# A change to a kernel

A Trainium2 kernel in raw Bass. Each change is traced through the code before it is run; then its result is given, and at the end why.

## The inputs

From the reference program:

~~~python
D_MODEL = 2048
BATCH = 1
SEQ = 512
DEPTH = 1
DEC_BATCH = 8
DEC_SEQ = 8
PAST_LEN = 2048
PAGE_SIZE = 128
HEAD_DIM_A = 64
N_HEADS_A = D_MODEL // 128
N_KV_A = N_HEADS_A // 4
GROUP_A = N_HEADS_A // N_KV_A
WINDOW = 128
ATTN_BLOCK = 128
N_HEADS_R = 8
DK_R = D_MODEL // (4 * N_HEADS_R)
DV_R = 2 * DK_R
RET_CHUNK = 128
PEER_HEADS = 8
N_KEYS = 128
N_EXPERTS = N_KEYS * N_KEYS
PEER_TOPK = 16
D_KEY = 256
D_KEY_HALF = D_KEY // 2
PEER_BLOCK = 128
PLE_DIM = 256
ROPE_THETA = 10000.0
EPS = 1e-6
NEG_INF = -1e30
IN_SIZES = (N_HEADS_A * HEAD_DIM_A, N_KV_A * HEAD_DIM_A, N_KV_A * HEAD_DIM_A,
            N_HEADS_R * DK_R, N_HEADS_R * DK_R, N_HEADS_R * DV_R, N_HEADS_R * DV_R,
            D_MODEL, D_MODEL)
IN_COLS = sum(IN_SIZES)
kernel_name = "hybrid_swa_retention_peer_step"
_drawn_inputs = setup_inputs
def setup_inputs(seed: int = 0) -> dict:
    key = jax.random.key(seed)
    ks = jax.random.split(key, 24)
    f = jnp.float32
    nrm = lambda k, shape, s=1.0: jax.random.normal(k, shape, f) * s
    gain = lambda k, shape: 1.0 + 0.02 * jax.random.normal(k, shape, f)
    return {
        "x_prompt": nrm(ks[0], (BATCH, SEQ, D_MODEL)),
        "x_sample": nrm(ks[1], (DEC_BATCH, DEC_SEQ, D_MODEL)),
        "cache_k_win": nrm(ks[2], (DEPTH, DEC_BATCH, WINDOW, N_KV_A, HEAD_DIM_A)),
        "cache_v_win": nrm(ks[3], (DEPTH, DEC_BATCH, WINDOW, N_KV_A, HEAD_DIM_A)),
        "state_ret": nrm(ks[4], (DEPTH, DEC_BATCH, N_HEADS_R, DK_R, DV_R)),
        "p_prompt": nrm(ks[5], (DEPTH, BATCH, SEQ, PLE_DIM)),
        "p_sample": nrm(ks[6], (DEPTH, DEC_BATCH, DEC_SEQ, PLE_DIM)),
        "ln1": gain(ks[7], (DEPTH, D_MODEL)),
        "w_in": nrm(ks[8], (DEPTH, D_MODEL, IN_COLS), D_MODEL ** -0.5),
        "attn_sinks": nrm(ks[9], (DEPTH, N_HEADS_A), 0.5),
        "ln_ret": gain(ks[10], (DEPTH, N_HEADS_R * DV_R)),
        "w_branch_attn": nrm(ks[11], (DEPTH, N_HEADS_A * HEAD_DIM_A, D_MODEL), (N_HEADS_A * HEAD_DIM_A) ** -0.5),
        "w_branch_ret": nrm(ks[12], (DEPTH, N_HEADS_R * DV_R, D_MODEL), (N_HEADS_R * DV_R) ** -0.5),
        "w_out": nrm(ks[13], (DEPTH, D_MODEL, D_MODEL), D_MODEL ** -0.5),
        "ln2": gain(ks[14], (DEPTH, D_MODEL)),
        "w_peer_query": nrm(ks[15], (DEPTH, D_MODEL, PEER_HEADS * D_KEY), D_MODEL ** -0.5),
        "peer_sub_keys": nrm(ks[16], (DEPTH, 2, N_KEYS, D_KEY_HALF), D_KEY_HALF ** -0.5),
        "peer_u": nrm(ks[17], (DEPTH, N_EXPERTS, D_MODEL), D_MODEL ** -0.5),
        "peer_v": nrm(ks[18], (DEPTH, N_EXPERTS, D_MODEL), PEER_HEADS ** -0.5),
        "ln_ple": gain(ks[19], (DEPTH, D_MODEL)),
        "w_ple_gate": nrm(ks[20], (DEPTH, D_MODEL, D_MODEL), D_MODEL ** -0.5),
        "w_ple_proj": nrm(ks[21], (DEPTH, PLE_DIM, D_MODEL), PLE_DIM ** -0.5),
        "ln_final": gain(ks[22], (D_MODEL,)),
    }
def setup_inputs(seed=0):
    import zlib
    import numpy as np
    out = dict(_drawn_inputs(seed))
    spreads = {}
    factors = {'attn_sinks': 31.979, 'ln_ret': 11.412, 'ln_ple': 200.0, 'ln_final': 22.543, 'ln2': 9.599}
    for name, (base, spread) in spreads.items():
        noise = np.random.default_rng([zlib.crc32(name.encode()), seed]).standard_normal(out[name].shape)
        drawn = base * np.exp(spread * noise) if base else spread * noise
        out[name] = __import__('jax').numpy.asarray(drawn.astype(out[name].dtype))
    for name, factor in factors.items():
        out[name] = (out[name] * factor).astype(out[name].dtype)
    return out
~~~

## The kernel

This version passes the check below. Parts that the changes do not touch are left out, as marked.

~~~python
from contextlib import ExitStack, contextmanager
import numpy as np
import concourse.bass as bass
from concourse import mybir
F32 = mybir.dt.float32
F32R = mybir.dt.float32r
U32 = mybir.dt.uint32
ALU = mybir.AluOpType
ACT = mybir.ActivationFunctionType
AX = mybir.AxisListType
P = 128
D = 2048
KD = D // P
NP_TOK, NB_S, NS_S = 512, 8, 8
T = NP_TOK + NB_S * NS_S
# ... lines 16 to 20 left out
PH, NK, TOPK = 8, 128, 16
# ... lines 22 to 29 left out
N_SPILL = 40
# ... lines 31 to 33 left out
B_Q = B_O + KD * 2
B_U = B_Q + KD * 2
NCHUNK = NK
GRP = 4
NG = NCHUNK // GRP
GT = 32
NGT = T // GT
NPRE = NG
PRE = NPRE * GRP
TX = 64
TG = P + TX
XS = TX // NG
GR_X = 4 + XS
NK_G = GR_X * NG
TD = T - TG
ND = TD // GT
UA = 24
UG = 4 * ND
# ... lines 52 to 54 left out
NV = 8 * NG
SKIP = NV
SGRP = 2 * GRP
NS = NG // 2
# ... lines 59 to 64 stand in the diff
A_O = A_BR + 2 * KD
A_Q = A_O + KD
A_PG = A_Q + KD
R_IN, R_U = 0, N_SPILL
# ... lines 69 to 80 left out
        self.eng, self.sem, self.n, self.loops = eng, sem, 0, []
    def did(self, ins):
        ins.then_inc(self.sem, 1)
        self.n += 1
    def wait(self, back=0):
        v = self.n - back
        for reg, per in self.loops:
            v = reg * per + v
        self.eng.wait_ge(self.sem, v)
# ... lines 90 to 98 left out
def at_step(base, loops, scale=1):
    v = base
    for reg, per in loops:
        v = reg * (per * scale) + v
    return v
def halves(ap):
    return ap.rearrange("p (a b) -> p a b", a=2)
def build(nc, d, o):
    ctx = ExitStack()
    with ctx:
        base = (nc.sbuf_base + 63) // 64 * 64
        limit = base + nc.sbuf_bytes_remaining - 64
        def at(name, shape, dt, offset):
            size = 4
            for s in shape[1:]:
                size *= s
            assert offset % 4 == 0 and base + offset + size <= limit, (name, offset, size, limit - base)
            return nc.alloc_sbuf_tensor_at(name, shape, dt, offset=base + offset)
        def run(start, *items):
            out = []
            for name, shape, dt in items:
                out.append(at(name, shape, dt, start))
                size = 4
                for s in shape[1:]:
                    size *= s
                start += (size + 31) // 32 * 32
            return out, start
        TB = T * 4
        (raw, whi, wlo), e = run(0, ("w_raw", [P, 2, 8, P], F32), ("w_hi", [P, 2, 8, P], F32R),
                                 ("w_lo", [P, 2, 8, P], F32R))
        (ones, ident, iota, lns, ln_ret, sink_q, nsink_q, sink_r, nsink_r, sub_k, cdec, rms_m, rstd), e = run(
            e, ("ones", [P, P], F32), ("ident", [P, P], F32), ("iota", [P, P], F32),
            ("lns", [P, 4, KD], F32), ("ln_ret_c", [P, HR], F32), ("sink_q", [P, 8, 2], F32),
            ("nsink_q", [P, 8, 2], F32), ("sink_r", [P, 1], F32), ("nsink_r", [P, 1], F32),
            ("sub_k", [P, 2, NK], F32), ("cdec", [P, 2, 4], F32), ("rms_m", [P, T], F32), ("rstd", [P, T], F32))
        gsp = at("gsp", [P, 2, T], F32, e - 2 * TB)
        rA = e
        rX = rA
        rM = rA + KD * TB
# ... lines 138 to 153 left out
        (kb, vr_s), _ = run(rT, ("kb", [P, NB_S, P], F32), ("vr_s", [P, DVR], F32))
        (spill, stg), _ = run(rA + 34 * TB, ("spill", [P, 2, T], F32), ("stg", [P, 2, T], F32))
        (att, s_prompt, mkd), _ = run(
            rA + 36 * TB, ("att", [P, 2, 2, P], F32), ("s_prompt", [P, 4, P], F32), ("mkd", [P, HR, NB_S], F32))
# ... lines 158 to 161 left out
        (cross, intra, qs), _ = run(rZ, ("cross", [P, 4, 192], F32), ("intra", [P, HR, P], F32),
                                    ("qs", [P, NB_S, 2, 4 * NS_S], F32))
# ... lines 164 to 170 left out
        (ck, cv, mask_c), _ = run(rR, ("ck", [P, 2, 2, P], F32), ("cv", [P, 2, 256], F32), ("mask_c", [P, P], F32))
        s0 = [at(f"s0_{t}", [P, NB_S, P], F32, offset) for t, offset in enumerate((rK, rS, rS + 4096, rR))]
        (gn_sq, head_h), _ = run(rZ, ("gn_sq", [P, 2, T], F32), ("head_h", [P, HR, HR], F32))
# ... lines 174 to 180 left out
        (br_t,), _ = run(rZ, ("br_t", [P, 3, T], F32))
        (qf, work, tv, ti, wv, wi, comb, hot, bv, bi, bab, bf, gij, gmx), e = run(
            rM, ("qf", [P, 2, T], F32), ("work", [P, TT, NK], F32), ("tv", [P, TT, 16, TOPK], F32),
            ("ti", [P, TT, 16, TOPK], F32), ("wv", [P, TT, TOPK], F32), ("wi", [P, TT, TOPK], U32),
            ("comb", [P, PH, 256], F32), ("hot", [P, P, TOPK], F32), ("bv", [P, TT, PH, TOPK], F32), ("bi", [P, P], U32),
            ("bab", [P, 2, P], U32), ("bf", [P, 2, P], F32), ("gij", [P, TT, 3, P], F32),
            ("gmx", [P, TT, PH], F32))
        rT_I = rH - 2656
        assert e <= rT_I
        (row_i, act_i, g_sel, sel_x, tok, tok_x, part), e = run(
            rT_I, ("row_i", [P, NG, GR_X], U32), ("act_i", [P, NG, GR_X], U32), ("g_sel", [P, NG, GR_X], F32), ("sel_x", [P, TX], F32),
            ("tok", [P, 1], F32), ("tok_x", [P, 1], F32), ("part", [P, 1], F32))
        assert e <= rH
        (gij_t, oh_cur, oh_j), _ = run(
            rZ, ("gij_t", [P, T, 3], F32), ("oh_cur", [P, 2, GT, 3], F32), ("oh_j", [P, 2, 4, P], F32R))
        (g_st, oh_i, oh_hi), e = run(rM, ("g_st", [P, 2, NK, GT], F32), ("oh_i", [P, 2, 4, 2, P], F32R),
                                     ("oh_hi", [P, 2, GT], F32R))
        assert e <= rT_I
# ... lines 199 to 206 stand in the diff
            rH, ("v_raw", [P, 2, 8, P], F32), ("v_hi", [P, 2, 8, P], F32R), ("v_lo", [P, 2, 8, P], F32R),
            ("rows", [P, GR_X - 1, D], F32), ("acc", [P, D], F32))
        assert e <= rZ
# ... lines 210 to 216 stand in the diff
        v_block = v_rows.rearrange("(n k p) (j m c) -> n j m p k c", k=GRP, p=P, j=8, m=2)
        w_value = d["w"][W_V:W_V + NV].rearrange("(n j) p (m k c) -> n j m p k c", j=8, m=2, k=GRP)
        def v_place(b):
            return W_V + 16 * (b // 16) + 8 * (b % 2) + b % 16 // 2
        act_flat = d["asp"].rearrange("c p (t o) -> (c p t) o", o=1)
# ... lines 222 to 224 left out
        (proj, sg, rms2, rstd2), _ = run(rM, ("proj", [P, KD, T], F32), ("sg", [P, 2, T], F32),
                                         ("rms2", [P, T], F32), ("rstd2", [P, T], F32))
        p_hi = at("p_hi", [P, 2, T], F32R, rZ + 4 * TB)
        p_raw, p_lo = at("p_raw", [P, 2, T], F32, rR), at("p_lo", [P, 2, T], F32R, rR)
        PS = ctx.enter_context(nc.psum_tensor("PS", [P, 8, 512], F32))
# ... lines 230 to 245 left out
        S = {n: ctx.enter_context(nc.semaphore("s_" + n)) for n in names}
        s_raw = [S["raw0"], S["raw1"]]
        s_hi, s_lo, s_used, s_free_a, s_free_b = S["hi"], S["lo"], S["used"], S["free_a"], S["free_b"]
        block = ctx.enter_context(nc.Block())
        @block.sync
        def _(sp):
# ... lines 252 to 261 left out
            def gates_in(g):
                u = g % 2
                if g == G_PUT:
                    sp.wait_ge(S["g_ev"], 8 * ND + 2)
                    for q in range(2):
                        sp.wait_ge(S[f"gput{q}"], 16 * (ND // 2))
                if g >= G_PUT + 2:
                    sp.wait_ge(S["fuc"], GRP * (g - 1 - G_PUT))
# ... lines 270 to 272 left out
            def fused_in(g):
                if g:
# ... lines 275 to 290 stand in the diff
            loads(2, B_U + 2 * GATES_AT[0] + 2)
            for t in range(GATES_AT[0], NCHUNK - 1):
                for q in range(2):
                    load(B_U + 2 * t + 2 + q)
                if t in GATES_AT:
                    gates_in(G_PUT + GATES_AT.index(t))
                if t in FUSE_AT:
                    fused_in(FUSE_AT.index(t))
# ... lines 299 to 305 stand in the diff
            sp.wait_ge(s_used, B_PG)
            for b in range(2, 4):
                value_load(b)
# ... lines 309 to 327 stand in the diff
                sp.dma_start(raw[:, u].rearrange("p m c -> p (m c)"), d["w"][B_PG + SKIP + u]).then_inc(s_raw[u], 16)
            loads(B_PG + 2, N_BLOCKS, SKIP)
            for n in range(KD // 2):
                sp.wait_ge(S["yd"], 2 * n + 2)
                sp.dma_start(o["y"][:, 2 * n:2 * n + 2], x[:, 2 * n:2 * n + 2]).then_inc(S["out"], 16)
            sp.wait_ge(S["out"], 16 * (KD // 2))
            sp.wait_ge(S["win_out"], 32)
            sp.wait_ge(S["kv_out"], 32)
            sp.wait_ge(S["sp_out"], 16)
            for u in range(2):
                sp.wait_ge(S[f"spill{u}"], 16 * (N_SPILL // 2))
                sp.wait_ge(S["s0_out"], 64)
        @block.gpsimd
        def _(pool):
# ... lines 342 to 383 left out
            def gates(p):
# ... lines 385 to 432 left out
            for u in range(2):
                pool.wait_ge(S[f"spill{u}"], 16 * (N_SPILL // 2))
# ... lines 435 to 446 left out
            pool.dma_start(x[:], d["xT"]).then_inc(S["x_again"], 16)
            def split(b, loops=()):
# ... lines 449 to 463 stand in the diff
                with pool.Fori(0, n // 2) as i:
                    for u in range(2):
                        put(t0 + u, [i])
            puts(0, UA)
            with pool.Fori(0, ND // 2) as i:
                for u in range(2):
                    for c in range(4):
                        put(UA + 4 * u + c, [i], 4)
# ... lines 472 to 506 stand in the diff
            for g in range(NG):
                for i in range(GR_X):
                    if g < NG - 1:
# ... lines 510 to 512 left out
            def add_square(r, k):
# ... lines 514 to 516 left out
                nc.gpsimd.tensor_tensor(ss[:], ss[:], sq4[:, k % 4], ALU.add).then_inc(S["ssq"], 1)
# ... lines 518 to 522 left out
        def _(act):
            def split(b, loops=()):
                act.wait_ge(s_raw[b % 2], at_step(16 * (b // 2 + 1), loops, 8))
                if b >= 2:
                    act.wait_ge(s_used, at_step(b - 1, loops))
                nc.scalar.activation(whi[:, b % 2], raw[:, b % 2], ACT.Copy).then_inc(s_hi, 1)
# ... lines 529 to 743 left out
            def plain(t, loops=(), per=2):
                bl = [(r, 2 * per) for r in loops]
                split(B_U + 2 * t + 2, bl)
                split(B_U + 2 * t + 3, bl)
                gelu_out(t, [(r, per // 2) for r in loops])
# ... lines 749 to 764 left out
            with act.Fori(0, ND // 2 - 1) as i:
                for c in range(8):
                    plain(UA + 8 + c, [i], 8)
                    relay(i * 4 + c // 2, 6 + c % 2)
# ... lines 769 to 783 stand in the diff
                if b >= 4:
                    act.wait_ge(S["v_used"], at_step(b - 3, bl))
                elif b < 2:
                    act.wait_ge(s_used, B_PG - 1 + b)
                nc.scalar.activation(v_slot(b)[1], v_slot(b)[0], ACT.Copy).then_inc(S["v_hi"], 1)
            for t in range(UA + UG, NCHUNK - 1):
                plain(t)
                if t - UA - UG < len(late):
# ... lines 792 to 815 stand in the diff
                act.wait_ge(S["v_used"], NV - 3 + u)
                nc.scalar.activation(whi[:, u], raw[:, u], ACT.Copy).then_inc(s_hi, 1)
            def square(r, k):
# ... lines 819 to 823 left out
                    act.wait_ge(S["ssq"], (KD - 1) * r + max(k - 4, 0))
                    dst = sq4[:, k % 4]
# ... lines 826 to 832 stand in the diff
                    split(B_PG + 1 + (k + 1) // 4)
            split(B_PG + 6)
# ... lines 835 to 837 left out
            def sigmoid(t):
                act.wait_ge(s_free_b, N_SPILL + NCHUNK + t + 1)
                nc.scalar.activation(sg[:, t % 2], sg[:, t % 2], ACT.Sigmoid).then_inc(S["sgm"], 1)
            def squared_and_weighed(t):
# ... lines 842 to 844 left out
                nc.scalar.activation(x[:, t], x[:, t], ACT.Copy, scale=lns[:, 3, t:t + 1]).then_inc(S["xl"], 1)
# ... lines 846 to 858 left out
        def _(dve):
            ch = Chain(dve, S["chain"])
            v = nc.vector
            def split(b, loops=()):
                dve.wait_ge(s_hi, at_step(b + 1, loops))
                v.tensor_tensor(wlo[:, b % 2], raw[:, b % 2], whi[:, b % 2].bitcast(F32), ALU.subtract
                                ).then_inc(s_lo, 1)
# ... lines 866 to 1208 left out
            def add_output(j):
# ... lines 1210 to 1212 left out
                xt = halves(x[:, j])
# ... lines 1214 to 1235 left out
            def query(t, loops=()):
                bl, tl = [(r, 4) for r in loops], [(r, 2) for r in loops]
# ... lines 1238 to 1344 left out
                              ).then_inc(S["trf_g"], 1)
            dve.wait_ge(S["trf_g"], TT)
# ... lines 1347 to 1360 stand in the diff
            for r, tt, first in fix:
                ch.did(v.tensor_scalar(tok[r], part[r], float(first), None, ALU.add))
                ch.did(v.scalar_tensor_tensor(f_sel[r, :, 0:4], four(gij[r, tt, 1]), float(NK), four(gij[r, tt, 2]),
                                              ALU.mult, ALU.add))
            for r in parts:
# ... lines 1366 to 1376 stand in the diff
                u = b % 2
                if n == 0 and b >= 2:
                    dve.wait_ge(S[f"gput{u}"], at_step(16 * (b // 2), [(r, 16) for r in loops]))
                both = PS[:, 2 * (n % 2):2 * (n % 2) + 2].rearrange("p b (q r i) -> p (b q) i r", q=2, r=2)
                v.tensor_reduce(g_st[:, u, :, 4 * n:4 * n + 4].rearrange("p i q -> p q i"), both, axis=AX.X,
                                op=ALU.add).then_inc(S["g_ev"], 1)
            def one_hots(b, loops=()):
# ... lines 1384 to 1391 left out
                for n in range(8):
                    dve.wait_ge(S["g_mm"], at_step(8 * b + n + 1, l8))
# ... lines 1394 to 1409 left out
            dve.sem_inc(S["g_ev"], 2)
# ... lines 1411 to 1415 left out
            for n in (6, 7):
                dve.wait_ge(S["g_mm"], 8 * ND + n - 5)
                gate_out(ND - 1, n)
            dve.wait_ge(S["oh"], TD // 4)
# ... lines 1420 to 1452 stand in the diff
            turns = [(s, i) for s in range(NS)
                     for i in ((7, 8, 9, 10, 11, 12, 13) if s == 0 else
                               (1, 2, 3, 4, 5, 6, 7, 8, 9, 10, 11, 12, 13) if s < 6 else
                               (1, 2, 3, 4, 5, 6, 8, 9, 10, 11, 12, 13))]
# ... lines 1457 to 1462 stand in the diff
                        for m in range(2):
                            if m == 0:
# ... lines 1465 to 1472 stand in the diff
                    if not last or i < 13:
                        value_low(16 * s + i + 3)
                    if (s, i) in turns:
                        n = turns.index((s, i))
                        if n % GR_X == 0:
                            picked(n // GR_X)
                        axpy(n)
                    if last and i == 13:
                        dve.wait_ge(S["p"], 16)
                        for q in range(2):
# ... lines 1483 to 1505 stand in the diff
                    v.tensor_tensor(xt, xt, src[:, :, c], ALU.add).then_inc(S["gx"], 1)
            def projected(n):
                q, m = n // 4, n % 4
                if m < 3:
                    dve.wait_ge(S["vt"], 8 * NS + 3 * q + m + 1)
# ... lines 1511 to 1513 left out
            def low_part(k):
                dve.wait_ge(S["hhi"], 4 * KD + k + 1)
                v.scalar_tensor_tensor(h_lo[:, k], x[:, k], lns[:, 2, k:k + 1], h_hi[:, k].bitcast(F32), ALU.mult,
                                       ALU.subtract).then_inc(S["h_done"], 1)
            def root(r):
# ... lines 1519 to 1522 left out
                    split(B_PG + 7)
                dve.wait_ge(S["rt"], 3 if r == 2 else 5)
# ... lines 1525 to 1534 stand in the diff
                    low_part((n - 3) // 2)
                if n in (5, 9, 13):
# ... lines 1537 to 1543 left out
            def ple(t, loops=(), more=True):
                bl, tl = [(r, 4) for r in loops], [(r, 2) for r in loops]
                more = more and (t > 0 or loops)
                if more:
                    split(B_PG + 6 + 2 * t, bl)
                dve.wait_ge(s_used, at_step(B_PG + 6 + 2 * t, bl))
                v.tensor_tensor(halves(sg[:, t % 2]), ring_b(t), halves(rstd2[:]), ALU.mult).then_inc(s_free_b, 1)
                if more:
                    split(B_PG + 7 + 2 * t, bl)
                dve.wait_ge(S["sgm"], at_step(t + 1, tl))
# ... lines 1554 to 1567 left out
        def _(pe):
            mm = nc.tensor.matmul
            def tile(dst, w, slot_k, xh, xl, ks, first, last, at=0):
                slot, m, kt = slot_k
                wh = whi[:, slot].rearrange("p (m k) c -> p m k c", k=kt)
                wl = wlo[:, slot].rearrange("p (m k) c -> p m k c", k=kt)
# ... lines 1574 to 1908 left out
            def query(t, loops=()):
                pe.wait_ge(s_free_a, at_step(A_Q + t - 1, [(r, 2) for r in loops]))
                if t == 0:
                    for s in range(2):
                        pe.wait_ge(s_lo, B_Q + s + 1)
                        for k in range(8):
                            pe.wait_ge(S["h_done"], 2 * KD + 8 * s + k + 1)
                            ins = tile(ring_a(0), None, (s, 0, 8), h_hi, h_lo, [8 * s + k], s + k == 0, s * k == 7,
                                       at=k)
# ... lines 1918 to 1941 left out
            def plain(t, loops=()):
                pe.wait_ge(s_free_b, at_step(N_SPILL + t - 1, [(r, 2) for r in loops]))
                full_tile(ring_b(t), B_U + 2 * t, h_hi, h_lo, [(r, 4) for r in loops], None if t or loops else 3 * KD)
# ... lines 1945 to 1962 left out
            with pe.Fori(0, UG // 2) as i:
                for c in range(2):
                    t = UA + c
                    pe.wait_ge(s_free_b, i * 2 + (N_SPILL + t - 1))
                    for s in range(2):
                        pe.wait_ge(s_lo, i * 4 + (B_U + 2 * t + s + 1))
                        for k in range(8):
                            ins = tile(ring_b(t), None, (s, 0, 8), h_hi, h_lo, [8 * s + k], s + k == 0, s * k == 7,
                                       at=k)
# ... lines 1972 to 1977 left out
                            pe.wait_ge(S["g_ev"], i * 4 + (n + 1))
                            for q in range(4):
# ... lines 1980 to 1990 stand in the diff
                        pe.wait_ge(S["v_free"], at_step(KD * s + 2 * j - 6, tl))
                    elif j == 2:
                        pe.wait_ge(s_free_b, N_SPILL + NCHUNK)
                    for k in range(SGRP):
                        b = 16 * s + 2 * j + k // GRP
                        if k % GRP == 0:
                            pe.wait_ge(S["v_lo"], at_step(b + 1, bl))
                        if j == 0:
                            pe.wait_ge(S["a_rdy"], at_step(SGRP * s + k + 1, [(r, SGRP * n) for r, n in loops]))
# ... lines 2000 to 2018 stand in the diff
                    ins = pe.transpose(PS[:, 4 + q, f * P:(f + 1) * P], acc[:, (4 * q + f) * P:(4 * q + f + 1) * P],
                                       ident[:])
                ins.then_inc(S["gx_t"], 1)
            for f in range(KD):
                ins = mm(PS[:, 2 + f * TX // 512, f * TX % 512:f * TX % 512 + TX], acc_x[:, f * P:(f + 1) * P], sel_x[:], start=True, stop=True)
            ins.then_inc(S["gx_t"], 1)
# ... lines 2025 to 2030 left out
            for q in range(4):
                pe.wait_ge(s_lo, B_PG + q + 1)
# ... lines 2033 to 2039 stand in the diff
            pe.wait_ge(s_free_a, A_PG + KD)
            pe.wait_ge(S["ssq"], 3 * (KD - 1))
            summed(ss[:])
            full_tile(ring_b(1), B_PG + 6, h_hi, h_lo)
            with pe.Fori(1, KD // 2) as i:
                for u in range(2):
                    pe.wait_ge(s_free_b, i * 2 + (N_SPILL + NCHUNK + u - 1))
# ... lines 2047 to 2098 left out
def kernel(**inputs):
# ... lines 2100 to 2118 left out
    def feature_major(a, b, k):
        both = np.concatenate([a.reshape(-1, k * P), b.reshape(-1, k * P)])
# ... lines 2121 to 2142 left out
    d["asp"] = nc.dram_tensor("act_scr", (PRE, P, T), F32, kind="Internal").ap()
    d["g_scr"] = nc.dram_tensor("gate_scr", (NGT, P, NK, GT), F32, kind="Internal").ap()
# ... lines 2145 to 2157 left out
~~~

## The check

Each version is built for the chip and then run in the instruction-level simulator with its race detector on. The run must end, and the outputs must be finite and agree with the reference within bounds. A version can fail by a data race, a semaphore race, a deadlock, NaN or inf, wrong values, a read of memory that it has not written, or a refusal by the build. The simulator fills memory that was never written with NaN and refuses most reads of bytes that still belong to an earlier tile.

## Change 1, to the kernel above

~~~diff
--- before.py
+++ after.py
@@ -59,6 +59,10 @@
 NVT = KD * NS
 G_PUT = (UA + UG) // GRP + 1
 T_PUT = GRP * G_PUT
+TY = 32
+TN = TD - TY
+SY = 12
+Y_AT = [SGRP * SY + 2 + 3 * n // 4 for n in range(TY)]
 FUSE_AT = [T_PUT - 2 + round(2.7 * g) for g in range(G_PUT)]
 GATES_AT = [T_PUT - 3] + [GRP * g - 3 for g in range(G_PUT + 1, NG)]
 A_IN, A_BR = 0, N_FEAT
@@ -199,8 +203,8 @@
         (a_hi, a_lo, acc_x, row_x), e = run(rM, ("a_hi", [P, SGRP, TD], F32R), ("a_lo", [P, SGRP, TD], F32R),
                                             ("acc_x", [P, D], F32), ("row_x", [P, D], F32))
         assert e <= rT_I
-        (fu_a, fu_g, gates), e = run(rM + (2 * SGRP - 1) * TD * 4, ("fu_a", [P, GRP, TD], F32),
-                                     ("fu_g", [P, ND, GRP, GT], F32), ("gates", [P, 2, ND, GRP, GT], F32))
+        (fu_a, fu_g, gates), e = run(rM + (2 * SGRP - 1) * TD * 4, ("fu_a", [P, GRP, TN], F32),
+                                     ("fu_g", [P, ND - 1, GRP, GT], F32), ("gates", [P, 2, ND, GRP, GT], F32))
         assert e <= rT_I
         (gl,), _ = run(rZ, ("gl", [P, 2, GRP, TD], F32))
         (raw2, whi2, wlo2, rows, acc), e = run(
@@ -210,7 +214,14 @@
         rE = rZ + 7 * TB
         assert rZ + 2 * GRP * TD * 4 <= rE
         (a_el, a_sel), _ = run(rE, ("a_el", [P, NK_G], F32), ("a_sel", [P, NK_G], F32))
-        (f_one, f_sel), _ = run(rE, ("f_one", [P, P], F32), ("f_sel", [P, NG, GR_X], F32))
+        (f_one, f_sel), e = run(rE, ("f_one", [P, P], F32), ("f_sel", [P, NG, GR_X], F32))
+        assert e <= rE + 2 * NK_G * 4
+        (row_iy, act_iy, g_y, a_el_y, a_sel_y, sel_y, f_y, tok_y), _ = run(
+            rE + 2 * NK_G * 4, ("row_iy", [P, TY], U32), ("act_iy", [P, TY], U32), ("g_y", [P, TY], F32),
+            ("a_el_y", [P, TY], F32), ("a_sel_y", [P, TY], F32), ("sel_y", [P, TY], F32), ("f_y", [P, 2, TY], F32),
+            ("tok_y", [P, 1], F32))
+        rows_y = at("rows_y", [P, 2, D], F32, rM)
+        sum_y = at("sum_y", [P, D], F32, rM + 2 * SGRP * TD * 4 + D * 4)
         def row_buf(i):
             return rows[:, i] if i < GR_X - 1 else row_x[:]
         v_rows = nc.dram_tensor("v_rows", (NK * NK, D), F32, kind="Internal").ap()
@@ -275,16 +286,17 @@
                     sp.wait_ge(S["fst"], 16 * g)
                 for q in range(2):
                     sp.wait_ge(S[f"asp{q}"], 16 * (2 * g + 2))
-                sp.dma_start(fu_a[:], d["asp"][GRP * g:GRP * (g + 1), :, 0:TD].rearrange("c p t -> p c t")
+                sp.dma_start(fu_a[:], d["asp"][GRP * g:GRP * (g + 1), :, 0:TN].rearrange("c p t -> p c t")
                               ).then_inc(S["fgl"], 16)
                 sp.dma_start(fu_g[:].rearrange("p b i t -> p b (i t)"),
-                              d["g_scr"][0:ND, :, GRP * g:GRP * (g + 1)].rearrange("b j i t -> j b (i t)")
+                              d["g_scr"][0:ND - 1, :, GRP * g:GRP * (g + 1)].rearrange("b j i t -> j b (i t)")
                               ).then_inc(S["fgl"], 16)
             def load(b):
                 sp.wait_ge(s_lo, b - 1)
                 sp.dma_start(raw[:, b % 2].rearrange("p m c -> p (m c)"), d["w"][b]).then_inc(s_raw[b % 2], 16)
-            def gated_inputs(g, u, loops=()):
-                sp.dma_start(gl[:, u], d["asp"][bass.ds(at_step(GRP * g, [(r, SGRP * n) for r, n in loops]), GRP), :, 0:TD]
+            def gated_inputs(g, u, loops=(), w=TD):
+                sp.dma_start(gl[:, u, :, 0:w],
+                             d["asp"][bass.ds(at_step(GRP * g, [(r, SGRP * n) for r, n in loops]), GRP), :, 0:w]
                              .rearrange("c p t -> p c t")).then_inc(S[f"gl{u}"], 16)
             for u in range(2):
                 sp.dma_start(raw[:, u].rearrange("p m c -> p (m c)"), d["w"][u]).then_inc(s_raw[u], 16)
@@ -299,7 +311,7 @@
                 if t == NCHUNK - 5:
                     sp.wait_ge(S["fst"], 16 * 2)
                     for g in range(2):
-                        gated_inputs(g, g)
+                        gated_inputs(g, g, w=TN)
             for b in range(2):
                 sp.wait_ge(s_lo, B_PG + b - 1)
                 value_load(b)
@@ -309,19 +321,21 @@
             sp.wait_ge(S["fst"], 16 * G_PUT)
             for u in range(2):
                 sp.wait_ge(S[f"asp{u}"], 16 * (PRE // 2))
-            def values(s, loops=(), more=True):
+            def values(s, loops=(), more=True, w=TD):
                 bl = [(r, 16 * n) for r, n in loops]
                 for i in range(16):
                     if more and i in (2, 6):
                         u = i // 4
                         sp.wait_ge(S["a_rdy"], at_step(SGRP * s + GRP * (u + 1), [(r, SGRP * n) for r, n in loops]))
-                        gated_inputs(2 * s + 2 + u, u, loops)
+                        gated_inputs(2 * s + 2 + u, u, loops, w)
                     b = 16 * s + i + 4
                     if more or i < 12:
                         sp.wait_ge(S["v_lo"], at_step(b - 3, bl))
                         value_load(b, loops)
-            with sp.Fori(0, NS - 1) as i:
-                values(0, [(i, 1)])
+            with sp.Fori(0, SY - 1) as i:
+                values(0, [(i, 1)], w=TN)
+            with sp.Fori(0, NS - SY) as i:
+                values(SY - 1, [(i, 1)])
             values(NS - 1, more=False)
             for u in range(2):
                 sp.wait_ge(S["v_lo"], NV - 3 + u)
@@ -449,15 +463,12 @@
                 pool.wait_ge(s_hi, at_step(b + 1, loops))
                 nc.gpsimd.tensor_tensor(wlo[:, b % 2], raw[:, b % 2], whi[:, b % 2].bitcast(F32), ALU.subtract
                                         ).then_inc(s_lo, 1)
-            def put(t, loops=(), per=1, more=True, gated=False):
+            def put(t, loops=(), per=1, more=True):
                 bl, tl = [(r, 4 * per) for r in loops], [(r, 2 * per) for r in loops]
                 if more:
                     split(B_U + 2 * t + 2, bl)
                     split(B_U + 2 * t + 3, bl)
-                if gated:
-                    pool.wait_ge(S["fuc"], at_step(t - T_PUT + 1, tl))
-                else:
-                    pool.wait_ge(s_free_b, at_step(N_SPILL + t + 1, tl))
+                pool.wait_ge(s_free_b, at_step(N_SPILL + t + 1, tl))
                 pool.dma_start(d["asp"][at_step(t, tl)], gsp[:, t % 2]).then_inc(S[f"asp{t % 2}"], 16)
             pool.wait_ge(s_lo, B_U + 2)
             def puts(t0, n):
@@ -472,35 +483,56 @@
                     pool.wait_ge(S["g_ev"], i * 16 + (8 * u + 10))
                     pool.dma_start(d["g_scr"][i * 2 + u], g_st[:, u]).then_inc(S[f"gput{u}"], 16)
             puts(UA + UG, T_PUT - UA - UG)
-            with pool.Fori(0, (NCHUNK - 2 - T_PUT) // 2) as i:
-                for u in range(2):
-                    put(T_PUT + u, [i], gated=True)
-            put(NCHUNK - 2, gated=True)
-            put(NCHUNK - 1, more=False, gated=True)
+            def put_gated(t):
+                pool.wait_ge(S["fuc"], t - T_PUT + 1)
+                pool.dma_start(d["asp"][t], gsp[:, t % 2]).then_inc(S[f"asp{t % 2}"], 16)
+            def pick_y(n):
+                pool.indirect_dma_start(a_el_y[:, n:n + 1], None, act_flat,
+                                        bass.IndirectOffsetOnAxis(ap=act_iy[:, n].unsqueeze(1), axis=0)
+                                        ).then_inc(S[f"el{2 * n // TY}"], 16)
+            def row_y(n):
+                if n >= 2:
+                    pool.wait_ge(S["axpy"], n - 1)
+                pool.indirect_dma_start(rows_y[:, n % 2], None, v_rows,
+                                        bass.IndirectOffsetOnAxis(ap=row_iy[:, n].unsqueeze(1), axis=0)
+                                        ).then_inc(S[f"row{n % 2}"], 16)
+            for t in range(T_PUT, NCHUNK):
+                put_gated(t)
+                if t == SGRP * SY:
+                    pool.wait_ge(S["index"], 1)
+                    for u in range(2):
+                        pool.wait_ge(S[f"asp{u}"], 16 * SGRP * SY // 2)
+                    pool.wait_ge(S["relaid"], 32 * NV)
+                q = t - SGRP * SY
+                if 0 <= q < 6:
+                    for n in range(8 * q, 8 * q + 8) if q < 2 else range(4 * q + 8, 4 * q + 12):
+                        pick_y(n)
+                for n in range(TY):
+                    if Y_AT[n] == t + 1:
+                        row_y(n)
             def pick(n):
                 pool.indirect_dma_start(a_el[:, n:n + 1], None, act_flat,
                                         bass.IndirectOffsetOnAxis(ap=act_i[:, n // GR_X, n % GR_X].unsqueeze(1), axis=0)
                                         ).then_inc(S[f"el{n // GR_X % 2}"], 16)
             def row(n):
                 if n >= GR_X:
-                    pool.wait_ge(S["axpy"], n - GR_X + 3)
+                    pool.wait_ge(S["axpy"], TY + n - GR_X + 3)
                 pool.indirect_dma_start(row_buf(n % GR_X), None, v_rows,
                                         bass.IndirectOffsetOnAxis(ap=row_i[:, n // GR_X, n % GR_X].unsqueeze(1), axis=0)
                                         ).then_inc(S[f"row{n % GR_X}"], 16)
-            pool.wait_ge(S["index"], 1)
             pool.wait_ge(s_used, B_PG)
             nc.gpsimd.memset(acc[:], 0.0).then_inc(S["axpy"], 1)
             for u in range(2):
                 pool.wait_ge(S[f"asp{u}"], 16 * (PRE // 2))
             for n in range(GR_X):
                 pick(n)
-            pool.wait_ge(S["relaid"], 32 * NV)
             for n in range(GR_X - 1):
                 row(n)
             pool.dma_start(p_raw[:], d["pT"]).then_inc(S["p"], 16)
             pool.wait_ge(S["fst"], 16 * G_PUT)
             pool.wait_ge(S["fuc"], NCHUNK - GRP - T_PUT)
             nc.gpsimd.memset(acc_x[:], 0.0).then_inc(S["axpy"], 1)
+            pool.wait_ge(S["gx_t"], 1)
             row(GR_X - 1)
             for n in range(GR_X, 2 * GR_X):
                 pick(n)
@@ -769,15 +801,15 @@
             late = [(n, j) for n in range(4 * (ND // 2 - 1), N_FEAT) for j in (6, 7)]
             def fused_out(g):
                 act.wait_ge(S["fuz"], GRP * (g + 1))
-                act.dma_start(d["asp"][GRP * g:GRP * (g + 1), :, 0:TD].rearrange("c p t -> p c t"), fu_a[:]
+                act.dma_start(d["asp"][GRP * g:GRP * (g + 1), :, 0:TN].rearrange("c p t -> p c t"), fu_a[:]
                               ).then_inc(S["fst"], 16)
-            def high(c, loops=(), turn=False):
+            def high(c, loops=(), turn=False, w=TD):
                 g, k = c // GRP, c % SGRP
                 if turn:
                     act.wait_ge(S["v_used"], at_step(16 * (c // SGRP) - 1 + k // GRP, [(r, 16 * n) for r, n in loops]))
                 if k % GRP == 0:
                     act.wait_ge(S[f"gl{g % 2}"], at_step(16 * (g // 2 + 1), [(r, 16 * n) for r, n in loops]))
-                nc.scalar.activation(a_hi[:, k], gl[:, g % 2, k % GRP], ACT.Copy).then_inc(S["ahi"], 1)
+                nc.scalar.activation(a_hi[:, k, 0:w], gl[:, g % 2, k % GRP, 0:w], ACT.Copy).then_inc(S["ahi"], 1)
             def value_high(b, loops=()):
                 bl = [(r, 16 * n) for r, n in loops]
                 act.wait_ge(S[f"v_raw{b % 4}"], at_step(16 * (b // 4 + 1), [(r, 4 * n) for r, n in loops], 16))
@@ -792,24 +824,28 @@
                     relay(*late[t - UA - UG])
                 if t - 1 in FUSE_AT:
                     fused_out(FUSE_AT.index(t - 1))
+                if t == NCHUNK - 5:
+                    act.wait_ge(S["axpy"], TY)
                 if t >= NCHUNK - 5:
                     for c in range(2 * (t - NCHUNK + 5), 2 * (t - NCHUNK + 5) + 2):
-                        high(c)
+                        high(c, w=TN)
             value_high(0)
             act.wait_ge(s_used, B_PG)
             gelu_out(NCHUNK - 1)
             value_high(1)
             value_high(2)
-            def values(s, loops=(), more=True):
+            def values(s, loops=(), more=True, w=TD):
                 for i in range(16):
                     if more or i < 13:
                         value_high(16 * s + i + 3, loops)
                     if more and i >= 14:
                         for k in range(GRP):
-                            high(SGRP * (s + 1) + GRP * (i - 14) + k, loops, True)
-            values(0)
-            with act.Fori(0, NS - 2) as i:
-                values(1, [(i, 1)])
+                            high(SGRP * (s + 1) + GRP * (i - 14) + k, loops, True, w)
+            values(0, w=TN)
+            with act.Fori(0, SY - 2) as i:
+                values(1, [(i, 1)], w=TN)
+            with act.Fori(0, NS - SY) as i:
+                values(SY - 1, [(i, 1)])
             values(NS - 1, more=False)
             for u in range(2):
                 act.wait_ge(s_raw[u], 16 * (B_PG // 2 + 1))
@@ -826,7 +862,7 @@
                 nc.scalar.activation(dst, x[:, k], ACT.Square).then_inc(S["sqd"], 1)
             for k in range(KD):
                 if k == 0:
-                    act.wait_ge(S["gx"], 9)
+                    act.wait_ge(S["gx"], 11)
                 nc.scalar.activation(h_hi[:, k], x[:, k], ACT.Copy, scale=lns[:, 2, k:k + 1]).then_inc(S["hhi"], 1)
                 square(2, k)
                 if k in (4, 8, 12, 15):
@@ -1347,14 +1383,19 @@
             fix = ((slice(0, 64), 4, NP_TOK), (slice(64, P), 3, NP_TOK - P))
             parts = [slice(TX * q, TX * q + TX) for q in range(P // TX)]
             src_x = slice(TD % P, TD % P + TX)
+            quarters = [slice(TY * q, TY * q + TY) for q in range(4)]
+            src_y = slice(TN % P, TN % P + TY)
             each = lambda ap: ap.rearrange("p (a b) -> p a b", b=XS)
             four = lambda ap: ap.rearrange("p (a b) -> p a b", b=4)
             ch.did(v.tensor_tensor(f_one[:], iota[:], ident[:], ALU.mult))
             ch.did(v.tensor_reduce(sel_x[:], ident[:].rearrange("p (e t) -> p t e", t=TX), AX.X, ALU.add))
+            ch.did(v.tensor_reduce(sel_y[:], ident[:].rearrange("p (e t) -> p t e", t=TY), AX.X, ALU.add))
             for r, tt, first in fix:
                 ch.did(v.tensor_copy(g_sel[r, :, 0:4], four(gij[r, tt, 0])))
             for r in parts:
                 ch.did(v.tensor_copy(g_sel[r, :, 4:], each(gij[src_x, TD // P, 0, r])))
+            for r in quarters:
+                ch.did(v.tensor_copy(g_y[r], gij[src_y, TN // P, 0, r]))
             ch.wait()
             ch.did(v.tensor_reduce(part[:], f_one[:], AX.X, ALU.add))
             ch.wait()
@@ -1366,11 +1407,23 @@
                 ch.did(v.tensor_scalar(tok_x[r], part[r], float(TD - r.start), None, ALU.add))
                 ch.did(v.scalar_tensor_tensor(f_sel[r, :, 4:], each(gij[src_x, TD // P, 1, r]), float(NK),
                                               each(gij[src_x, TD // P, 2, r]), ALU.mult, ALU.add))
+            for r in quarters:
+                ch.did(v.tensor_scalar(tok_y[r], part[r], float(TN - r.start), None, ALU.add))
+                ch.did(v.scalar_tensor_tensor(f_y[r, 0], gij[src_y, TN // P, 1, r], float(NK),
+                                              gij[src_y, TN // P, 2, r], ALU.mult, ALU.add))
             ch.wait()
             ch.did(v.tensor_copy(row_i[:], f_sel[:]))
+            ch.did(v.tensor_copy(row_iy[:], f_y[:, 0]))
+            ch.did(v.tensor_scalar(f_y[:, 1], f_y[:, 0], float(SGRP * SY * P), None, ALU.is_lt))
             ch.wait()
+            ch.did(v.tensor_tensor(f_y[:, 0], f_y[:, 0], f_y[:, 1], ALU.mult))
+            ch.did(v.tensor_tensor(g_y[:], g_y[:], f_y[:, 1], ALU.mult))
+            ch.wait()
+            ch.did(v.tensor_scalar(f_y[:, 0], f_y[:, 0], float(T), tok_y[:], ALU.mult, ALU.add))
             ch.did(v.tensor_scalar(f_sel[:, :, 0:4], f_sel[:, :, 0:4], float(T), tok[:], ALU.mult, ALU.add))
             ch.did(v.tensor_scalar(f_sel[:, :, 4:], f_sel[:, :, 4:], float(T), tok_x[:], ALU.mult, ALU.add))
+            ch.wait()
+            ch.did(v.tensor_copy(act_iy[:], f_y[:, 0]))
             ch.wait()
             v.tensor_copy(act_i[:], f_sel[:]).then_inc(S["index"], 1)
             def gate_out(b, n, loops=()):
@@ -1420,33 +1473,49 @@
             def fused(g):
                 dve.wait_ge(S["fgl"], 32 * (g + 1))
                 for k in range(GRP):
-                    both = fu_a[:, k].rearrange("p (b t) -> p b t", b=ND)
+                    both = fu_a[:, k].rearrange("p (b t) -> p b t", b=ND - 1)
                     v.tensor_tensor(both, both, fu_g[:, :, k], ALU.mult).then_inc(S["fuz"], 1)
             def gated(t):
                 g, k = t // GRP, t % GRP
                 if k == 0:
                     dve.wait_ge(S[f"fgc{g % 2}"], 16 * ((g - G_PUT) // 2 + 1))
                 dve.wait_ge(s_free_b, N_SPILL + t + 1)
-                both = gsp[:, t % 2, 0:TD].rearrange("p (b t) -> p b t", b=ND)
-                v.tensor_tensor(both, both, gates[:, g % 2, :, k], ALU.mult).then_inc(S["fuc"], 1)
-            def low(c, loops=()):
+                b = ND if t >= SGRP * SY else ND - 1
+                both = gsp[:, t % 2, 0:GT * b].rearrange("p (b t) -> p b t", b=b)
+                v.tensor_tensor(both, both, gates[:, g % 2, 0:b, k], ALU.mult).then_inc(S["fuc"], 1)
+            def picked_y(q):
+                c = slice(q * TY // 2, (q + 1) * TY // 2)
+                dve.wait_ge(S[f"el{q}"], 16 * TY // 2)
+                v.tensor_tensor(a_sel_y[:, c], a_el_y[:, c], g_y[:, c], ALU.mult).then_inc(S["a_sel"], 1)
+                dve.wait_ge(S["a_sel"], q + 1)
+            def axpy_y(n):
+                dve.wait_ge(S[f"row{n % 2}"], 16 * (n // 2 + 1))
+                acc_y = PS[:, 0:4].rearrange("p b c -> p (b c)")
+                if n:
+                    dve.wait_ge(S["axpy"], n)
+                    v.scalar_tensor_tensor(acc_y, rows_y[:, n % 2], a_sel_y[:, n:n + 1], acc_y, ALU.mult,
+                                           ALU.add).then_inc(S["axpy"], 1)
+                else:
+                    v.tensor_scalar(acc_y, rows_y[:, 0], a_sel_y[:, 0:1], None, ALU.mult).then_inc(S["axpy"], 1)
+            def low(c):
                 g, k = c // GRP, c % SGRP
-                dve.wait_ge(S["ahi"], at_step(c + 1, [(r, SGRP * n) for r, n in loops]))
-                v.tensor_tensor(a_lo[:, k], gl[:, g % 2, k % GRP], a_hi[:, k].bitcast(F32), ALU.subtract
+                w = TN if c < SGRP * SY else TD
+                dve.wait_ge(S["ahi"], c + 1)
+                v.tensor_tensor(a_lo[:, k, 0:w], gl[:, g % 2, k % GRP, 0:w], a_hi[:, k, 0:w].bitcast(F32), ALU.subtract
                                 ).then_inc(S["a_rdy"], 1)
-            def value_low(b, loops=()):
-                dve.wait_ge(S["v_hi"], at_step(b + 1, [(r, 16 * n) for r, n in loops]))
+            def value_low(b):
+                dve.wait_ge(S["v_hi"], b + 1)
                 q = v_slot(b)
                 v.tensor_tensor(q[2], q[0], q[1].bitcast(F32), ALU.subtract).then_inc(S["v_lo"], 1)
             def picked(g):
-                dve.wait_ge(S[f"el{g % 2}"], 16 * GR_X * (g // 2 + 1))
+                dve.wait_ge(S[f"el{g % 2}"], 16 * TY // 2 + 16 * GR_X * (g // 2 + 1))
                 c = slice(GR_X * g, GR_X * (g + 1))
                 v.tensor_tensor(a_sel[:, c], a_el[:, c], g_sel[:, g], ALU.mult).then_inc(S["a_sel"], 1)
-                dve.wait_ge(S["a_sel"], g + 1)
+                dve.wait_ge(S["a_sel"], g + 3)
             def axpy(n):
                 i = n % GR_X
-                dve.wait_ge(S[f"row{i}"], 16 * (n // GR_X + 1))
-                dve.wait_ge(S["axpy"], n + 2)
+                dve.wait_ge(S[f"row{i}"], 16 * (n // GR_X + 1) + (16 * TY // 2 if i < 2 else 0))
+                dve.wait_ge(S["axpy"], TY + n + 2)
                 dst = acc if i < 4 else acc_x
                 v.scalar_tensor_tensor(dst[:], row_buf(i), a_sel[:, n:n + 1], dst[:], ALU.mult,
                                        ALU.add).then_inc(S["axpy"], 1)
@@ -1457,6 +1526,7 @@
             assert len(turns) == NK_G
             def values(s):
                 last = s == NS - 1
+                w = TN if s < SY else TD
                 for i in range(16):
                     j = i // 2
                     if i % 2:
@@ -1465,8 +1535,8 @@
                                 dve.wait_ge(S["vt"], 8 * s + j + 1)
                             else:
                                 dve.wait_ge(S["v_used"], 16 * s + i + 1)
-                            xt = x[:, 2 * j + m, 0:TD]
-                            v.tensor_tensor(xt, xt, PS[:, (2 * j + m) % 8, 0:TD], ALU.add).then_inc(S["v_free"], 1)
+                            xt = x[:, 2 * j + m, 0:w]
+                            v.tensor_tensor(xt, xt, PS[:, (2 * j + m) % 8, 0:w], ALU.add).then_inc(S["v_free"], 1)
                     if not last and i >= 14:
                         for k in range(GRP):
                             low(SGRP * (s + 1) + GRP * (i - 14) + k)
@@ -1483,23 +1553,43 @@
                             hi_lo(p_raw[:, q], p_hi[:, q], p_lo[:, q]).then_inc(S["p_done"], 1)
                     if last and i >= 14:
                         split(B_PG + i - 14)
-            for t in range(T_PUT - 1, NCHUNK):
-                if t - 1 in FUSE_AT:
-                    fused(FUSE_AT.index(t - 1))
-                if t == NCHUNK - 1:
+            for g in range(G_PUT):
+                if FUSE_AT[g] < T_PUT - 1:
+                    fused(g)
+            dve.wait_ge(s_lo, B_U + 2 * T_PUT + 2)
+            for t in range(T_PUT, NCHUNK):
+                turn = [n for n in range(TY) if Y_AT[n] == t]
+                if t < NCHUNK - 1:
+                    split(B_U + 2 * t + 2)
+                    if t - 1 in FUSE_AT:
+                        fused(FUSE_AT.index(t - 1))
+                    elif len(turn) == 2:
+                        axpy_y(turn.pop(0))
+                    split(B_U + 2 * t + 3)
+                else:
                     dve.wait_ge(S["fst"], 16 * G_PUT)
                     for c in range(SGRP):
                         low(c)
                     value_low(0)
-                if t >= T_PUT:
-                    gated(t)
+                gated(t)
+                for n in turn:
+                    if n % (TY // 2) == 0:
+                        picked_y(2 * n // TY)
+                    axpy_y(n)
+                if t == NCHUNK - 4:
+                    dve.wait_ge(S["axpy"], TY)
+                    v.tensor_copy(sum_y[:], PS[:, 0:4].rearrange("p b c -> p (b c)")).then_inc(S["gx"], 1)
+                if t == NCHUNK - 2:
+                    dve.wait_ge(S["gx_t"], 1)
+                    xt = x[:, :, TN:TD]
+                    v.tensor_tensor(xt, xt, PS[:, 0].rearrange("p (f t) -> p f t", t=TY), ALU.add).then_inc(S["gx"], 1)
             for b in range(1, 3):
                 value_low(b)
             for s in range(NS):
                 values(s)
             dve.wait_ge(S["v_free"], NVT)
             def gathered(q):
-                dve.wait_ge(S["gx_t"], q + 1)
+                dve.wait_ge(S["gx_t"], q + 2)
                 src = PS[:, 4 + q, :].rearrange("p (f t) -> p f t", f=4)
                 for c, t0 in ((slice(64, P), NP_TOK - 64), (slice(0, 64), NP_TOK)):
                     xt = x[:, 4 * q:4 * q + 4, t0:t0 + 64]
@@ -1525,10 +1615,10 @@
                 inverse_root(rstd2, rms2)
             for q in range(4):
                 gathered(q)
-            dve.wait_ge(S["gx_t"], 5)
+            dve.wait_ge(S["gx_t"], 6)
             xt = x[:, :, TD:TD + TX]
             v.tensor_tensor(xt, xt, PS[:, 2:4, :].rearrange("p b (f t) -> p (b f) t", t=TX), ALU.add).then_inc(S["gx"], 1)
-            dve.wait_ge(S["gx"], 9)
+            dve.wait_ge(S["gx"], 11)
             for n in range(KD):
                 projected(n)
                 if n >= 3 and n % 2 == 1:
@@ -1980,11 +2070,17 @@
                                 ins = mm(PS[:, 2 * (n % 2) + q // 2, q % 2 * 256:q % 2 * 256 + 256], oh_j[:, n % 2, q],
                                          oh_i[:, n % 2, q].rearrange("p r i -> p (r i)"), start=True, stop=True)
                             ins.then_inc(S["g_mm"], 1)
-            with pe.Fori(0, (NCHUNK - UA - UG) // 2) as i:
+            with pe.Fori(0, (NCHUNK - 2 - UA - UG) // 2) as i:
                 for u in range(2):
                     plain(UA + UG + u, [i])
-            pe.wait_ge(S["g_ev"], 8 * ND + 2)
-            def values(s, loops=()):
+            pe.wait_ge(S["gx"], 1)
+            for f in range(KD):
+                ins = mm(PS[:, 0, f * TY:(f + 1) * TY], sum_y[:, f * P:(f + 1) * P], sel_y[:], start=True, stop=True)
+            ins.then_inc(S["gx_t"], 1)
+            plain(NCHUNK - 2)
+            plain(NCHUNK - 1)
+            pe.wait_ge(S["gx"], 2)
+            def values(s, loops=(), w=TD):
                 bl, tl = [(r, 16 * n) for r, n in loops], [(r, KD * n) for r, n in loops]
                 for j in range(8):
                     if s or j >= 4:
@@ -2000,19 +2096,21 @@
                         _, wh, wl = v_slot(b)
                         wh = wh.rearrange("p (m k) c -> p m k c", k=GRP)
                         wl = wl.rearrange("p (m k) c -> p m k c", k=GRP)
-                        for r, (w, xx) in enumerate(((wh, a_hi), (wh, a_lo), (wl, a_hi))):
+                        for r, (vw, xx) in enumerate(((wh, a_hi), (wh, a_lo), (wl, a_hi))):
                             for m in range(2):
-                                ins = mm(PS[:, (2 * j + m) % 8, 0:TD], w[:, m, k % GRP], xx[:, k],
+                                ins = mm(PS[:, (2 * j + m) % 8, 0:w], vw[:, m, k % GRP], xx[:, k, 0:w],
                                          start=k + r == 0, stop=k == SGRP - 1 and r == 2)
                                 if r == 2 and m and k % GRP == GRP - 1:
                                     ins.then_inc(S["v_used"], 1)
                                 elif r == 2 and k == SGRP - 1:
                                     ins.then_inc(S["vt"], 1)
-            values(0)
-            with pe.Fori(0, NS - 2) as i:
-                values(1, [(i, 1)])
+            values(0, w=TN)
+            with pe.Fori(0, SY - 1) as i:
+                values(1, [(i, 1)], w=TN)
+            with pe.Fori(0, NS - SY - 1) as i:
+                values(SY, [(i, 1)])
             values(NS - 1)
-            pe.wait_ge(S["axpy"], NK_G + 2)
+            pe.wait_ge(S["axpy"], TY + NK_G + 2)
             for q in range(4):
                 pe.wait_ge(S["v_free"], NVT - 3 + q)
                 for f in range(4):
@@ -2033,7 +2131,7 @@
                 for m in range(4):
                     pe.wait_ge(s_free_a, A_PG + 4 * q + m - 1)
                     if q == 0 and m == 1:
-                        pe.wait_ge(S["gx"], 9)
+                        pe.wait_ge(S["gx"], 11)
                     tile(ring_a(m), None, (q % 2, m, 2), p_hi, p_lo, range(2), True, True
                          ).then_inc(S["vt"] if m < 3 else s_used, 1)
             full_tile(ring_b(0), B_PG + 4, h_hi, h_lo, h0=4 * KD)
~~~

### Trace

1. Inventory.
- Constants: T=576, TD=384, ND=12, G_PUT=19, T_PUT=76, TY=32, TN=352, SY=12. `Y_AT[n]` is 98+3n//4.
- Layout: `fu_a` and `fu_g` shrink. New small `*_y` tensors follow `rE + 2*NK_G*4`. `rows_y` sits at rM, `sum_y` at rM+24576+8192.
- SP: fused and gated loads narrow to TN, and `values` is split at SY.
- Pool: no more splits after T_PUT. `pick_y` and `row_y` are added, with `el*`, `row*` and `axpy` offsets moved.
- ACT: `high` widths, a wait on `axpy` TY, and `gx` 11.
- DVE: new selection math, `picked_y`, `axpy_y` into PSUM banks 0-3, the splits, the `sum_y` copy, and the `a_sel` wait at g+3.
- PE: fold matmuls before chunk 126, and widths.

2. Do the fused tensors still match their shapes? `fu_a` loads 0:TN = 352 = 11*32, and `fused` rearranges with b=ND-1=11. `fu_g` holds 11 blocks and its DMA names `0:ND - 1`. `gates` keeps 12, while `gated` takes 11 blocks below t=96 and 12 from there. These agree.

3. Selection math. TN//P=2 and TN%P=96, so `src_y` is partitions 96..127, and each quarter takes 32 slots. `tok_y` = p+352-32q. The chunk mask is expert < 12288. `act_iy` = masked expert*576+token, at most about 7.1 million, below the 2^24 that the Trainium skill gives for exact integers in VectorE's fp32 arithmetic. Masked entries get gate 0 and a legal index 0*576+token. Both SBUF inputs of each two-input operation share a start partition. `ch.wait()` separates each dependent stage. The final conversion to `act_iy` precedes another `ch.wait()` and then `index`, so the Pool gather is ordered.

4. Who splits which weight block? `puts(72, 4)` has Pool split through B_U+2*75+3 = B_U+153, leaving `s_lo` at B_U+154. DVE waits `s_lo, B_U + 2 * T_PUT + 2` = B_U+154, then begins with block B_U+154. At t=126 it splits B_U+254 and B_U+255, and t=127 splits none. The count is continuous and its incrementing engines are ordered.

5. Could the moved splits close a cycle with `fused`? FUSE_AT is 74,77,79,82,85,88,90,93,96,98,101,104,106,109,112,114,117,120,123. At DVE t=78, `split(B_U+158)` needs SP's load, which follows SP's `fused_in(1)` at 77. That needs `fst` 16, stored by ACT at t=75 after DVE's `fused(0)`. `fused(0)` runs before the loop, since 74 < 75. At the last one, t=124, the input was issued at SP t=123. No cycle appears.

6. Pool order for the new rows. At t=96 Pool waits `index`, `asp{u}` 768 and `relaid`. Picks run at q=0: 0..7, q=1: 8..15, q=2: 16..19, up to q=5: 28..31. That is 16 increments of 16 on each of `el0` and `el1`, which matches `16 * TY // 2`. `row_y(0)` and `row_y(1)` issue at t=97. `row_y(2)` issues at t=98 and waits `axpy` 1. The last issues at t=120. Every `axpy_y(n-2)` belongs to a turn at or before Pool's t, so this wait closes if DVE advances.

7. DVE's first gather turn, by hand. 3n//4 is 0 for n=0 and n=1, so at t=98 `turn` is [0, 1]. The branch `if t - 1 in FUSE_AT` asks for 97; the list has 96 and 98, not 97. Hence `elif len(turn) == 2: axpy_y(turn.pop(0))` runs `axpy_y(0)` between the two splits. What remains is [1]. Later `for n in turn: if n % (TY // 2) == 0: picked_y(...)` tests n=1 only. So `picked_y(0)` is not emitted before `axpy_y(0)`, and no later line emits it. `a_sel_y[:, 0:16]` is never written under that name.

8. The second half, by hand. n=16 gives 98+12=110, so `turn` is [16, 17]. Here t-1=109 is in FUSE_AT (74+round(35.1)=109), so `fused(13)` is taken and nothing is popped. The loop sees n=16 and calls `picked_y(1)`. It waits `el1` 256, which is met, multiplies, increments `a_sel` to 1, and then runs `dve.wait_ge(S["a_sel"], q + 1)` = 2. The other increment was due from `picked_y(0)`. The later `picked(g)` is on this same stalled DVE queue, and expects g+3. The wait can never be met. DVE stops in turn 110, its splits stop, PE and ACT starve, and the run hangs.

9. Does the t=98 read stop the run earlier? `a_sel_y` lies at rZ+16128+1536+512 = rZ+18176. The printed users of rZ, such as `gij_t`, `oh_cur` and `oh_j`, end below that; left-out lines may have written those bytes. If nothing wrote them, `axpy_y(0)` reads unwritten memory as its scalar. If something did, stale finite values multiply the rows, and the run goes on to the stall.

10. Is `sum_y` free at t=124? It spans rM+32768..40960. `fu_a` is 23040..28672, `fu_g` ..34304, `gates` slot 0 34304..40448, and slot 1 starts at 40448. Group 31 uses slot 1, and `gated(125)` to `gated(127)` read it after the copy. The first 512 bytes, block 0 of that slot, are overwritten by `sum_y`. This would be a second fault, giving wrong gates for tokens 0..31, but it lies beyond turn 110.

11. Other places. Fori trips on PE are 1+11+3+1=16, on ACT 1+10+4+1=16, and on SP 11+4+1=16. PE's width changes at s=12, SP's loads and ACT's highs at group s+1=12. `gx` reaches 1+1+8+1=11. `gx_t` shifts by one to 6. These close.

12. Weighing. The missing `picked_y(0)` is fixed by the unrolled program on every schedule. Its unconditional consequence is the `a_sel` wait for 2 with only one increment. The earlier read of `a_sel_y` could be reported first only if its bytes were never written, which the left-out lines decide. The `sum_y` overlap comes after the stall. The forecast is a hang, with an unwritten read as the runner-up.

Verdict before the run: it deadlocks (chance of passing: 3 in 100).

### Result

The version read memory that it had not written, or went out of bounds.

~~~text
RuntimeError: Attempt to read data for sbuf tensor a_sel_y_169 (id: 126) accessed memory that's potentially conflicting with
  - mask_p_98 (line 120, 
~~~

## Trying a fix

Step 7 found it: the popped `axpy_y(0)` skips `picked_y(0)`, so the refused read is `a_sel_y`; the bytes last held `mask_p_98`, where the message is cut. `picked_y` moves inside `axpy_y`. Step 10's overlap is mended too: 1024 bytes return `gates` slot 1 to rM+41472.

~~~diff
--- before.py
+++ after.py
@@ -204,5 +204,5 @@
                                             ("acc_x", [P, D], F32), ("row_x", [P, D], F32))
         assert e <= rT_I
-        (fu_a, fu_g, gates), e = run(rM + (2 * SGRP - 1) * TD * 4, ("fu_a", [P, GRP, TN], F32),
+        (fu_a, fu_g, gates), e = run(rM + (2 * SGRP - 1) * TD * 4 + 2 * GRP * TY * 4, ("fu_a", [P, GRP, TN], F32),
                                      ("fu_g", [P, ND - 1, GRP, GT], F32), ("gates", [P, 2, ND, GRP, GT], F32))
         assert e <= rT_I
@@ -1490,4 +1490,6 @@
                 dve.wait_ge(S["a_sel"], q + 1)
             def axpy_y(n):
+                if n % (TY // 2) == 0:
+                    picked_y(2 * n // TY)
                 dve.wait_ge(S[f"row{n % 2}"], 16 * (n // 2 + 1))
                 acc_y = PS[:, 0:4].rearrange("p b c -> p (b c)")
@@ -1574,6 +1576,4 @@
                 gated(t)
                 for n in turn:
-                    if n % (TY // 2) == 0:
-                        picked_y(2 * n // TY)
                     axpy_y(n)
                 if t == NCHUNK - 4:
~~~

Both halves of `a_sel_y` are now written before use, and `a_sel` reaches 1 at turn 98 and 2 at turn 110. Pool issues the first sixteen picks by t=97, so the earlier wait closes. `sum_y` ends at rM+40960, below slot 1, and the shifted run ends at rM+47616, as in the passing kernel. The main risk is an address or a wait in left-out lines that the early stop hid. Chance of passing: 80 in 100.

The patched version failed with a data race.

~~~text
RaceCondition: Single-core race (core 0)
WRITE(sum_y_174) without proper synchronization with prior op READ(fu_g_153) which is DVE instruction #3498, but this WRITE is only synchronized with DVE instructions through #3495.
Prior Instruction I-10524 : DVE TensorTensor wait:S[s_fgl]>=608 out=[dt.float32@fu_a_152_set:[[1408, 128], [1, 352]]] in=[dt.float32@fu_a_152_set:[[1408, 128], [1, 352]], dt.float32@fu_g_153_set:[[1408, 128], [128, 11], [1, 32]]] op=AluOpType.mult  update:S[s_fuz]++1
Current Instruction I-10534 : DVE TensorCopy wait:S[s_axpy]>=32 out=[dt.float32@sum_y_174_set:[[2048, 128], [1, 2048]]] in=[dt.float32@PS_set:[[4096, 128], [1, 2048]]]  update:S[s_gx]++1
~~~

### A second try, on top of the first

The first fault is gone: the run reached turn 124, and a fault hidden behind it now shows. `sum_y`, at rM+32768 to rM+40960, covers the end of `fu_g`, at rM+29696 to rM+35328. In turn 124 `fused(18)` reads `fu_g` as DVE instruction #3498, while the `sum_y` copy is synchronized with DVE only through #3495. Queue order does not satisfy the detector; the copy's only wait, `axpy` 32, does not cover that read. The change's own placement also had `sum_y` over `fu_g`, so its copy line lacked this wait from the start. Nineteen calls of `fused` give `fuz` 76. The copy also covers `gates` slot 0, last read by `gated(123)`; turn 124 brings `fuc` to 49. Waiting for both counts covers every overlapping DVE read without moving a tensor.

~~~diff
--- before.py
+++ after.py
@@ -1578,4 +1578,6 @@
                     axpy_y(n)
                 if t == NCHUNK - 4:
+                    dve.wait_ge(S["fuz"], GRP * G_PUT)
+                    dve.wait_ge(S["fuc"], t - T_PUT + 1)
                     dve.wait_ge(S["axpy"], TY)
                     v.tensor_copy(sum_y[:], PS[:, 0:4].rearrange("p b c -> p (b c)")).then_inc(S["gx"], 1)
~~~

Both awaited counts come from DVE instructions already issued: `fuz` 76 from `fused(18)` and `fuc` 49 from `gated(124)`, so neither wait can deadlock. After them the copy is ordered behind the reads of `fu_g` and of `gates` slot 0. Later users of those bytes wait for `fst`, `fuc` or `gx_t`. The remaining risk is the unrun tail: the split loops at SY, the shifted counts and the left-out lines. Chance of passing: 82 in 100.

The patched version passed the check.

The run confirms both edits for `a_sel_y` and the ordering of the copy; the patched version was not run on a chip. It cures the reported faults and keeps the change. The second patch adds only waits of DVE on its own earlier instructions; by the code it changes no computed value. The first message names `mask_p_98` as potentially conflicting and is then cut. No run tested the 1024-byte shift alone, or the `fuc` wait. That wait asks for 49 where 48 covers `gated(123)`; `gated(124)` reads slot 1. The first forecast looked to "left-out lines", but the hidden fault lay in the printed copy.

## Why change 1 failed

The deciding rule is the check's own: most reads of bytes that still belong to an earlier tile are refused, this one among them. Before the change, no path took an item out of the list: `picked(n // GR_X)` stood directly before `axpy(n)` for each group.

The second fault's rule comes from the race detector: a DVE write over bytes that an earlier DVE instruction reads needs a semaphore count covering that read or an explicit drain, even though both are on one engine. `sum_y` is new, so nothing wrote over `fu_g` this way before.

By the code, a chip would be harmed by the first fault. It would scale the first 16 gathered rows by whatever those bytes hold, and in turn 110 hang on the second `a_sel` increment (not run). No run shows harm on a chip from the second.

The trace in hindsight. Step 7 found the cause; steps 9 and 12 ranked it wrongly. Step 9 said "If something did, stale finite values multiply the rows, and the run goes on to the stall". The stated check refuses such a read of an earlier tile's bytes as well as of unwritten ones. Either history of those bytes is therefore a failure that arises at t=98, twelve turns before the stall in step 8. Step 12 let the left-out lines decide a question that the check had already settled.

Step 10's overlap with `gates` slot 1 stands on recount, and the patched version lacks it (fault not run). Step 10 also placed `sum_y` over the end of `fu_g`, but did not ask which count orders the copy after the reads of `fused(18)` in the same turn. The second run stopped on that.

To carry over. When an unrolled schedule pops items early on one branch, check that the setup keyed to an item's number runs on that branch too. If it does not, the first read of the missing result is met before any later semaphore shortfall, whether its bytes are unwritten or an earlier tile's. When a new tensor reuses bytes, look for the waits that cover every earlier read and write of them, even on the same engine.
